# A change to a kernel

A Trainium2 kernel in raw Bass. Each change is traced through the code before it is run; then its result is given, and at the end why.

## The inputs

From the reference program:

~~~python
D_MODEL = 1024
BATCH = 1
SEQ = 256
DEPTH = 2
EPS = 1e-6
ROPE_THETA = 500000.0
Q_BLOCK = 128
D_FF = 2816
NEG_BIG = -1e30
FORCE_SCORE = 1e9
A_HEADS = 6
A_Q_RANK = 192
A_KV_RANK = 128
A_NOPE = 64
A_ROPE = 32
A_V = 64
B_HEADS = 6
B_KV_GROUPS = 2
B_HPG = B_HEADS // B_KV_GROUPS
B_DH = 64
B_ROT = B_DH // 4
CMP_LEN = 32
CMP_STRIDE = 16
SLC_LEN = 64
SLC_TOPN = 16
WINDOW = 512
C_HEADS = 4
C_DH = 32
C_ROT = C_DH // 4
MIX_WIDTH = A_HEADS * A_V + B_HEADS * B_DH + C_HEADS * 2 * C_DH
A_COLS = A_Q_RANK + A_KV_RANK + A_ROPE
B_COLS = B_HEADS * B_DH + 6 * B_KV_GROUPS * B_DH + 3 * B_HEADS
C_COLS = 3 * C_HEADS * 2 * C_DH
IN_COLS = A_COLS + B_COLS + C_COLS
DEPTH_2 = 1
D_MIX = 2 * D_MODEL
D_SSD = D_MIX // 2
D_SC = D_MIX - D_SSD
SSD_HEADDIM = 64
SSD_HEADS = D_SSD // SSD_HEADDIM
SSD_GROUPS = 4
SSD_HPG = SSD_HEADS // SSD_GROUPS
SSD_STATE = 128
SSD_CONV = 4
D_XBC = D_SSD + 2 * SSD_GROUPS * SSD_STATE
CHUNK = 128
SC_GROUPS = 16
SC_CONV = 3
N_META = 16
TOP_K = 2
def setup_inputs(seed=0):
    out = dict(first_inputs(seed))
    for name, value in second_inputs(seed + 1).items():
        if name != "x":
            out[name + "_2"] = value
    return out
def setup_inputs(seed=0):
    import zlib
    import numpy as np
    out = dict(_drawn_inputs(seed))
    spreads = {}
    factors = {'mla_q_norm': 6.252,
     'mla_kv_norm': 6.299,
     'nsa_pe_k': 5.56,
     'diff_sub_norm': 3.485,
     'ssd_conv_b_2': 2.965,
     'ssd_norm_2': 3.706,
     'sc_norm_2': 3.328,
     'norm_ffn_2': 3.145,
     'router_group_b_2': 4.363,
     'router_expert_b_2': 4.185,
     'norm_final_2': 2.833}
    for name, (base, spread) in spreads.items():
        noise = np.random.default_rng([zlib.crc32(name.encode()), seed]).standard_normal(out[name].shape)
        drawn = base * np.exp(spread * noise) if base else spread * noise
        out[name] = jnp.asarray(drawn.astype(out[name].dtype))
    for name, factor in factors.items():
        out[name] = (out[name] * factor).astype(out[name].dtype)
    return out
~~~

## The kernel

This version passes the check below. Parts that the changes do not touch are left out, as marked.

~~~python
from contextlib import ExitStack
import numpy as np
import concourse.bass as bass
from concourse import mybir
F32 = mybir.dt.float32
F32R = mybir.dt.float32r
BF16 = mybir.dt.bfloat16
I32 = mybir.dt.int32
ALU = mybir.AluOpType
ACT = mybir.ActivationFunctionType
AX = mybir.AxisListType.X
P = 128
D = 1024
KT = D // P
# ... lines 15 to 23 left out
PROJ_UNITS = 9
# ... lines 25 to 43 left out
HEADS = 26
# ... lines 45 to 49 left out
K_ID = _take(128)
# ... lines 51 to 54 left out
K_MASK = _take(128)
# ... lines 56 to 98 left out
        self.sem, self.names, self.next = sem, list(names), 0
    def inc(self, name):
        assert self.names[self.next % len(self.names)] == name, (name, self.names[self.next % len(self.names)])
        self.next += 1
        return 1
    def at(self, name, round_=0):
        return round_ * len(self.names) + (self.names.index(name) + 1)
def build(nc, a, out):
    ctx = ExitStack()
    with ctx:
# ... lines 109 to 117 left out
        UH = sb("UH", [P, KT, TT], F32R)
# ... lines 119 to 125 left out
        K = sb("K", [P, K_COLS])
        GC = sb("GC", [P, 96])
        CW = sb("CW", [P, 104])
        eps = sb("eps", [P, 1])
# ... lines 130 to 140 left out
        YS = sb("YS", [P, 2, 12])
# ... lines 142 to 147 left out
        psum = ctx.enter_context(nc.psum_tensor("psum", [P, 8, 512], F32))
        parts = {"one": arena, "two": arena, "moe": arena}
        def own(part, name, shape, dt=F32):
            size = 4
            for s in shape[1:]:
                size *= s
            if dt == BF16:
                size //= 2
            t = nc.alloc_sbuf_tensor_at(name, shape, dt, offset=parts[part])
            parts[part] += (size + 31) // 32 * 32
            return t
# ... lines 159 to 182 left out
        VA = own("one", "VA", [P, 2, 384])
        VB = own("one", "VB", [P, 2, 512])
        STACK = own("one", "STACK", [P, 2, 2, T])
        H1 = own("one", "H1", [64, 2, 30])
        KCMP = own("one", "KCMP", [P, 32])
# ... lines 188 to 207 stand in the diff
        OCAT = TMP[:, :, :].rearrange("p k t -> p (k t)")[:, 0:2 * D].rearrange("p (t d) -> p t d", t=2)
        XIN = PROJ[:, 0:8, :].rearrange("p k t -> p (k t)").rearrange("p (t d) -> p t d", t=2)
        UNH = own("two", "UNH", [P, KT, TT], F32R)
        UNL = own("two", "UNL", [P, KT, TT], F32R)
        YH_AT = parts["two"]
# ... lines 213 to 233 left out
        DTX = own("two", "DTX", [P, 8, 48])
# ... lines 235 to 313 left out
        stacks_in = [sem(f"stacks_in_{n}") for n in "kv"]
# ... lines 315 to 332 left out
        def unit_ready(pe, g, c):
            pe.wait_ge(unit_low, 3 * g + (c + 4))
# ... lines 335 to 364 left out
        def late_std_act(act, i):
            act.wait_ge(stat, i + 1)
            act.activation(STD[:, SEQ], psum[:, 6, SEQ], ACT.Sqrt, scale=1.0 / D, bias=eps[:, :]).then_inc(std, 1)
# ... lines 368 to 380 left out
        def mlp_sp(sp, l, g, c0, wg, wu, wd, small=False):
# ... lines 382 to 402 left out
        def mlp_pe(pe, f, i, g, c0, u=U1):
# ... lines 404 to 444 left out
        def mlp_act(act, f, i, g, c0, trig=False):
# ... lines 446 to 460 left out
            if trig:
# ... lines 462 to 465 left out
                act.activation(COS[:, :, :], COS[:, :, :], ACT.Sin, scale=-1.0, bias=quarter[:, :]).then_inc(tables, 1)
# ... lines 467 to 481 left out
        def mlp_dve(dve, f, i, g, c0, vectors=False):
            def gate(g_, c, bank=G_BANK):
# ... lines 484 to 506 left out
            gate(g, c0 + 2, G_BANK_1)
# ... lines 508 to 522 left out
            with dve.Fori(2, STEPS - 1) as it:
                split_low(dve, g + it, c0 + 1)
                gate(g + it, c0 - 1)
# ... lines 526 to 531 left out
            gate(g, c0 + 3 * last - 1)
# ... lines 533 to 536 left out
        def mlp_residual(dve, f, g, c, i=None, gain=None):
# ... lines 538 to 541 left out
                    dve.wait_ge(unit_used, used(g, c))
                dve.scalar_tensor_tensor(out=X[:, 2 * j:2 * j + 2, SEQ], in0=two(psum[:, j, :]), scalar=0.5,
                                         in1=X[:, 2 * j:2 * j + 2, SEQ], op0=ALU.mult, op1=ALU.add).then_inc(x_ready, 1)
                if gain is not None and j:
                    late_low(dve, i, j - 1, gain)
# ... lines 547 to 555 stand in the diff
                + ([f"e{h + 3}"] if h < HEADS - 2 else [])
        def dve_pair(p, mid=()):
            h = 2 * p
            return ([f"m{h + 2}", f"m{h + 3}"] if h < HEADS - 2 else []) + [*mid, f"ev{p}"] \
# ... lines 560 to 579 stand in the diff
        C1 = MLP_UNITS
        C2 = C1 + PROJ_UNITS
        C3 = C2 + OUT_UNITS
        C_A, C_NSA, C_C = 96 ** -0.5, 64 ** -0.5, 32 ** -0.5
        ROTS = [(slice(QB0, QB1 + 1), slice(0, 2), 1), (slice(QB2, KC + 1), slice(2, 4), 1),
# ... lines 585 to 589 left out
        T_BANK, O_BANK = 6, 7
# ... lines 591 to 593 left out
        OUT_OF = {k: (u, m) for u, tiles in enumerate(OUT_TILES) for m, k in enumerate(tiles)}
# ... lines 595 to 637 left out
        def mixer_sp(sp, l, g):
# ... lines 639 to 656 left out
            def stacks(n, src):
                for gq in range(2):
                    r = slice(gq * 64, gq * 64 + 64)
                    sp.dma_start(STACK[0:64, n, gq, :], src[r, :]).then_inc(stacks_in[n], 16)
                    sp.dma_start(STACK[64:128, n, gq, 0:T - 1], src[r, 1:T]).then_inc(stacks_in[n], 16)
# ... lines 662 to 669 left out
            for j, (first, second) in enumerate(((B_KC, B_KC + P), (C_Q, C_Q + P), (C_Q + 256, C_Q + 384), (C_Q + 512, C_Q + 640),
# ... lines 671 to 676 left out
                elif j == 5:
# ... lines 678 to 681 left out
                    sp.dma_start(KA[ROPE, 1:6, :], KA[ROPE, 0:1, :].to_broadcast([32, 5, T])).then_inc(keys_copied, 16)
                    sp.wait_ge(AM.sem, AM.at("uq2", l))
# ... lines 684 to 706 left out
        def mixer_pe(pe, l, g, i):
# ... lines 708 to 731 left out
            def first_half(j):
                unit_ready(pe, g, C1 + j)
                if j - 2 in TOKEN_UNITS:
                    pe.wait_ge(AM.sem, AM.at("vb_c", l))
                elif j >= 2:
                    pe.wait_ge(DM.sem, DM.at(f"p{j - 2}", l))
                half_unit(j, 0)
            def second_half(j):
                half_unit(j, 1).then_inc(unit_used, 1)
            def unit(j):
                first_half(j)
                second_half(j)
            def score(h, t):
# ... lines 745 to 748 left out
                return pe.matmul(psum[:, b, P:3 * P], q[:, P:2 * P], k, start=False, stop=True, skip_group_check=True)\
                         .then_inc(PM.sem, PM.inc(f"s{h}"))
# ... lines 751 to 753 left out
            def pair_scores(h):
                for t in range(2):
                    score(h, t)
                    score(h + 1, t)
# ... lines 758 to 764 stand in the diff
                if h % 2 == 0 and h:
                    pe.wait_ge(DM.sem, DM.at(f"ev{h // 2 - 1}", l))
                _, _, v, c, _ = head_of(h)
                d = (h % 2) * P
                pe.matmul(psum[:, O_BANK, d:d + 64], PT[:, 0:P], v[:, 0, c:c + 64], start=(h % 2 == 0), stop=True, skip_group_check=True)
                pe.matmul(psum[:, O_BANK, d + 64:d + P], PT[:, P:2 * P], v[:, 0, c:c + 64], start=False, stop=False,
# ... lines 771 to 776 stand in the diff
                    pe.wait_ge(DM.sem, DM.at("m5", l))
                    pair_scores(6)
                elif h < 4:
                    scores(h + 2)
                values(h)
            def pair_begin(p):
                h = 2 * p
                transposed(h)
                if h < HEADS - 2:
                    pe.wait_ge(DM.sem, DM.at(f"m{h + 1}", l))
                    pair_scores(h + 2)
                values(h)
            def feature_tile(k):
                for t in range(2):
                    mm = pe.transpose(psum[:, O_BANK, T + t * P:T + t * P + P], OCAT[:, t, k * P:k * P + P], K[:, K_ID])
                mm.then_inc(PM.sem, PM.inc(f"ot{k}"))
            def tokens_to_features(tiles, bank):
                for n, k in enumerate(tiles):
                    for t in range(2):
                        mm = pe.transpose(psum[:, bank, n * T + t * P:n * T + t * P + P], OCAT[:, t, k * P:k * P + P], K[:, K_ID])
                return mm
            def out_part(k, ds_):
                u, m = OUT_OF[k]
                s = (C2 + u) % 3
                for d in ds_:
                    w = slice(m * D + d * P, m * D + d * P + P)
                    mm = mm3(pe, psum[:, d // 2, (d % 2) * T:(d % 2 + 1) * T], high[s][:, w], low[s][:, w],
                             UH[:, k, SEQ], UL[:, k, SEQ], start=(k == 0 and d % 2 == 0), stop=True)
                    if k == 5 and d % 2 and d < KT - 1:
                        mm.then_inc(PM.sem, PM.inc(f"x{d // 2}"))
                if ds_[-1] == KT - 1 and m == len(OUT_TILES[u]) - 1:
                    mm.then_inc(unit_used, 1)
            def out_tile(k, low_mark, ds_=range(KT)):
                u, m = OUT_OF[k]
                if m == 0:
                    unit_ready(pe, g, C2 + u)
                pe.wait_ge(DM.sem, DM.at(low_mark, l))
                out_part(k, ds_)
            opening_unit()
            unit_ready(pe, g, C1 + 1)
# ... lines 817 to 820 left out
            pe.wait_ge(AM.sem, AM.at("sq", l))
# ... lines 822 to 827 left out
            mm.then_inc(PM.sem, PM.inc("stat"))
# ... lines 829 to 832 left out
            for rows, n in ((slice(0, P), 0), (slice(0, 64), 1)):
                for h in range(6):
                    mm = pe.matmul(psum[0:96, 4 + h // 2, (h % 2) * T:(h % 2 + 1) * T], WUQ[rows, n, h * 96:h * 96 + 96],
                                   CQN[rows, n, :], start=(n == 0 and h % 2 == 0), stop=(n == 1), skip_group_check=True)
                    if n and h % 2:
                        mm.then_inc(PM.sem, PM.inc(f"uq{h // 2}"))
            unit(4)
            for h in range(6):
                if h % 2 == 0:
                    pe.wait_ge(AM.sem, AM.at(f"uq{h // 2}", l))
                mm = pe.matmul(psum[0:64, 4 + h // 2, (h % 2) * T:(h % 2 + 1) * T], WUKV[:, h * 128:h * 128 + 64],
                               CQN[:, 2, :], start=(h % 2 == 0), stop=True, skip_group_check=True)
            mm.then_inc(PM.sem, PM.inc("nope"))
            unit(5)
            pe.wait_ge(AM.sem, AM.at("nope", l))
# ... lines 848 to 850 left out
            mm.then_inc(PM.sem, PM.inc("mla_v"))
# ... lines 852 to 861 left out
            mm.then_inc(PM.sem, PM.inc("h1"))
            first_half(6)
            pe.wait_ge(AM.sem, AM.at("mla_v", l))
# ... lines 865 to 874 left out
            mm.then_inc(PM.sem, PM.inc("kv_cmp"))
            second_half(6)
            head(2)
            head(3)
            pe.wait_ge(AM.sem, AM.at("kv", l))
            for t in range(2):
                mm = pe.transpose(psum[:, 3, t * P:t * P + P], PROJ[:, CQ1, t * P:t * P + P], K[:, K_ID])
            mm.then_inc(PM.sem, PM.inc("gate_t"))
            first_half(7)
            pe.wait_ge(AM.sem, AM.at("gate", l))
# ... lines 885 to 889 left out
            mm.then_inc(PM.sem, PM.inc("s_cmp"))
            head(4)
            head(5)
            second_half(7)
            pe.wait_ge(DM.sem, DM.at("p_cmp", l))
            for n in range(4):
# ... lines 896 to 934 stand in the diff
            feature_tile(7)
            transposed(19)
            out_tile(6, "low6")
            pe.wait_ge(DM.sem, DM.at("low7", l))
            values(19)
            pair_begin(10)
            feature_tile(3)
            transposed(21)
            out_tile(7, "low7")
            pe.wait_ge(DM.sem, DM.at("low3", l))
            values(21)
            pair_begin(11)
            pe.wait_ge(DM.sem, DM.at("tile4", l))
            feature_tile(4)
            transposed(23)
            out_tile(3, "low3")
            pe.wait_ge(DM.sem, DM.at("low4", l))
            values(23)
            pair_begin(12)
            transposed(25)
            unit_ready(pe, g, C2 + 4)
            out_part(4, range(0, 4))
            values(25)
            out_part(4, range(4, 6))
            pe.wait_ge(DM.sem, DM.at("tile5", l))
            tokens_to_features((5,), T_BANK).then_inc(PM.sem, PM.inc("ot5"))
            out_part(4, range(6, KT))
            out_tile(5, "low5")
        def mixer_act(act, l, g):
            def high_of(n):
                split_high(act, g, C1 + n, UNIT if n < PROJ_UNITS else OUT_WIDTH[n - PROJ_UNITS] if n < PROJ_UNITS + OUT_UNITS else UNIT)
# ... lines 966 to 972 stand in the diff
                act.wait_ge(PM.sem, PM.at(f"t{h}", l))
                act.activation(PT[:, :], psum[:, T_BANK, 0:384], ACT.Copy).then_inc(AM.sem, AM.inc(f"pt{h}"))
            def token_values(j, mark, col):
                act.wait_ge(unit_used, used(g, C1 + j))
                for t in range(2):
                    ins = act.activation(VB[:, t, col:col + 256], psum[:, PROJ_BANK[j], t * 256:t * 256 + 256], ACT.Copy,
                                         scale=RSC[:, t:t + 1])
                ins.then_inc(AM.sem, AM.inc(mark))
            def head(h):
                probabilities(h)
                if h:
                    weights(h + 1)
            def feature_high(k):
                act.wait_ge(PM.sem, PM.at(f"ot{k}", l))
                act.activation(UH[:, k, SEQ], psum[:, O_BANK, T:2 * T], ACT.Copy).then_inc(AM.sem, AM.inc(f"high{k}"))
            def out_high(mark, ready, k0, n, bank):
                act.wait_ge(PM.sem, PM.at(ready, l))
                act.activation(UH[:, k0:k0 + n, SEQ], psum[:, bank, 0:n * T].rearrange("p (k t) -> p k t", k=n), ACT.Copy)\
                   .then_inc(AM.sem, AM.inc(mark))
            high_of(3)
            act.wait_ge(DM.sem, DM.at("p1", l))
            act.activation(CQN[:, :, :], PROJ[:, 0:3, :], ACT.Square).then_inc(AM.sem, AM.inc("sq"))
            high_of(4)
            act.wait_ge(PM.sem, PM.at("stat", l))
            act.activation(RTMP[:, 0:T], psum[:, 7, 0:T], ACT.Sqrt, scale=1.0 / 192, bias=eps[:, :])
            act.activation(RTMP[:, T:2 * T], psum[:, 7, T:2 * T], ACT.Sqrt, scale=1.0 / 128, bias=eps[:, :])\
               .then_inc(AM.sem, AM.inc("std"))
            high_of(5)
            act.wait_ge(DM.sem, DM.at("lam_in", l))
            act.activation(LAM[:, 2:4], LAM[:, 0:2], ACT.Exp).then_inc(AM.sem, AM.inc("lam"))
            high_of(6)
            for n in range(3):
                act.wait_ge(PM.sem, PM.at(f"uq{n}", l))
                act.activation(QA[:, 2 * n:2 * n + 2, :], two(psum[0:96, 4 + n, :]), ACT.Copy).then_inc(AM.sem, AM.inc(f"uq{n}"))
            high_of(7)
            act.wait_ge(PM.sem, PM.at("nope", l))
            for n in range(3):
                ins = act.activation(KA[0:64, 2 * n:2 * n + 2, :], two(psum[0:64, 4 + n, :]), ACT.Copy)
            ins.then_inc(AM.sem, AM.inc("nope"))
            act.wait_ge(PM.sem, PM.at("mla_v", l))
            for t in range(2):
                ins = act.activation(VA[:, t, :], psum[:, 6 + t, 0:384], ACT.Copy)
            ins.then_inc(AM.sem, AM.inc("mla_v"))
            weights(0)
            weights(1)
            act.wait_ge(PM.sem, PM.at("h1", l))
            act.activation(H1[:, :, :], psum[0:64, 3, 0:128].rearrange("p (n f) -> p n f", n=2)[:, :, 0:30], ACT.Exp, scale=-1.0)\
               .then_inc(AM.sem, AM.inc("h1e"))
# ... lines 1021 to 1023 left out
            act.wait_ge(PM.sem, PM.at("kv_cmp", l))
# ... lines 1025 to 1031 left out
            ins.then_inc(AM.sem, AM.inc("kv"))
            head(2)
            head(3)
            token_values(6, "vb_c", 256)
            act.wait_ge(PM.sem, PM.at("gate_t", l))
            act.activation(GSIG[:, :, :], psum[:, 3, 0:T].rearrange("p (t f) -> p t f", t=2)[:, :, 96:114], ACT.Exp, scale=-1.0)\
               .then_inc(AM.sem, AM.inc("gate"))
            high_of(9)
            head(4)
            act.wait_ge(DM.sem, DM.at("s_cmp", l))
            act.activation(PCMP[:, :, :], PCMP[:, :, :], ACT.Exp).then_inc(AM.sem, AM.inc("e_cmp"))
            head(5)
            weights(7)
# ... lines 1045 to 1070 stand in the diff
            act.wait_ge(DM.sem, DM.at("sub_sq", l))
            act.activation(DST[:, 8:16], DST[:, 0:8], ACT.Sqrt, scale=1.0 / 64, bias=eps[:, :])\
               .then_inc(AM.sem, AM.inc("sub_std"))
            probabilities(15)
            weights(17)
            probabilities(16)
            high_of(12)
            weights(18)
            feature_high(6)
            probabilities(17)
            weights(19)
            probabilities(18)
            weights(20)
            feature_high(7)
            probabilities(19)
            weights(21)
            probabilities(20)
            high_of(13)
            weights(22)
            feature_high(3)
            probabilities(21)
            weights(23)
            probabilities(22)
            high_of(14)
            weights(24)
            feature_high(4)
            probabilities(23)
            weights(25)
            probabilities(24)
            high_of(15)
            probabilities(25)
            out_high("high5", "ot5", 5, 1, T_BANK)
        def mixer_dve(dve, l, g, i):
# ... lines 1104 to 1109 left out
            def rotated(n):
                _, tiles, table = ROTS[n]
                dve.wait_ge(swapped[n], (64 if table == 1 else 128) * (l + 1))
                dve.tensor_tensor(SWAP[n], SWAP[n], SIN[:, table:table + 1, :].to_broadcast([P, 2, T]), ALU.mult)
                dve.drain()
                dve.wait_ge(LM.sem, LM.at(f"cos{n}", l))
# ... lines 1116 to 1138 stand in the diff
                dve.drain()
                dve.wait_ge(PM.sem, PM.at(f"o{2 * p + 1}", l))
                if p < 3:
                    dve.tensor_tensor(OCAT[:, :, p * P:p * P + P].rearrange("p t (m d) -> p m t d", m=2), values, factors, ALU.mult)\
                       .then_inc(DM.sem, DM.inc(f"ev{p}"))
                    return
# ... lines 1145 to 1153 stand in the diff
                if p % 2 == 0:
                    ins.then_inc(DM.sem, DM.inc(f"tile{(p - 8) // 2 + 3}"))
            def head(h):
                if h % 2:
                    weigh(h // 2)
                maxima(h + 2)
                if h % 2:
                    evacuate(h // 2)
            def pair_begin(p):
                weigh(p)
                if 2 * p < HEADS - 2:
                    maxima(2 * p + 2)
                    maxima(2 * p + 3)
            def feature_low(k):
                dve.wait_ge(AM.sem, AM.at(f"high{k}", l))
                dve.tensor_tensor(UL[:, k, SEQ], psum[:, O_BANK, T:2 * T], UH[:, k, SEQ].bitcast(F32), ALU.subtract)\
                   .then_inc(DM.sem, DM.inc(f"low{k}"))
            def out_low(mark, ready, k0, n, bank):
                dve.wait_ge(AM.sem, AM.at(ready, l))
                dve.tensor_tensor(UL[:, k0:k0 + n, SEQ], psum[:, bank, 0:n * T].rearrange("p (k t) -> p k t", k=n),
                                  UH[:, k0:k0 + n, SEQ].bitcast(F32), ALU.subtract).then_inc(DM.sem, DM.inc(mark))
# ... lines 1175 to 1178 left out
            dve.wait_ge(AM.sem, AM.at("std", l))
            dve.wait_ge(small_in, SMALLS * 16 * (l + 1))
            dve.tensor_copy(RSC[:, :], psum[:, 3, 0:2])
            dve.reciprocal(RTMP[:, :], RTMP[:, :])
# ... lines 1183 to 1193 left out
            dve.tensor_reduce(LAM[:, 0:2], RTMP[:, 0:64].rearrange("p (n f) -> p n f", n=2), AX, ALU.add)\
# ... lines 1195 to 1210 left out
            dve.wait_ge(AM.sem, AM.at("lam", l))
# ... lines 1212 to 1219 left out
            dve.wait_ge(LM.sem, LM.at("qcos", l))
            dve.tensor_tensor(QA[ROPE, :, :], QCOS[ROPE, :, :], QX[ROPE], ALU.add).then_inc(DM.sem, DM.inc("ra"))
            for n in range(2):
                dve.wait_ge(stacks_in[n], 64 * (l + 1))
                st = STACK[:, n, :, :].rearrange("p g (c s) -> p s g c", s=16)
                for half in range(2):
                    ins = dve.tensor_tensor(BLK[:, n, 8 * half:8 * half + 8, :, :], st[:, 0:16:2, :, half:half + 15],
                                            PE2[:, n, 8 * half:8 * half + 8].unsqueeze(2).unsqueeze(3).to_broadcast([P, 8, 2, 15]),
# ... lines 1228 to 1231 left out
            maxima(0)
            maxima(1)
            rotated(2)
            low_of(8)
            dve.wait_ge(AM.sem, AM.at("h1e", l))
            dve.tensor_scalar(H1[:, :, :], H1[:, :, :], 1.0, None, ALU.add).then_inc(DM.sem, DM.inc("h1a"))
            dve.drain()
            dve.reciprocal(H1[:, :, :], H1[:, :, :])
# ... lines 1240 to 1248 left out
            dve.wait_ge(AM.sem, AM.at("gate", l))
            dve.tensor_scalar(GSIG[:, :, :], GSIG[:, :, :], 1.0, None, ALU.add)
            dve.drain()
            dve.reciprocal(GSIG[:, :, :], GSIG[:, :, :])
            cmp_flat = PCMP[:, :, :].rearrange("p n c -> p (n c)")
            dve.wait_ge(PM.sem, PM.at("s_cmp", l))
# ... lines 1255 to 1259 left out
            dve.tensor_tensor(PCMP[:, :, :], PCMP[:, :, :], CSUM[:, :].unsqueeze(2).to_broadcast([P, 12, 32]), ALU.subtract)\
               .then_inc(DM.sem, DM.inc("s_cmp"))
            head(4)
            dve.wait_ge(AM.sem, AM.at("e_cmp", l))
            dve.tensor_reduce(CSUM[:, :], PCMP[:, :, :], AX, ALU.add)
            dve.drain()
            dve.tensor_tensor(cmp_flat, cmp_flat, K[:, K_CMP01], ALU.mult).then_inc(DM.sem, DM.inc("p_cmp"))
# ... lines 1267 to 1281 stand in the diff
                                        psum[:, 2 + gq, 0:384].rearrange("p (t j d) -> p t j d", t=2, j=3),
# ... lines 1283 to 1298 stand in the diff
            dve.drain()
            dve.tensor_reduce(DST[:, 0:8].rearrange("p (h t) -> p h t", h=4), squares_of, AX, ALU.add)\
               .then_inc(DM.sem, DM.inc("sub_sq"))
            dve.wait_ge(AM.sem, AM.at("sub_std", l))
            dve.reciprocal(DST[:, 16:24], DST[:, 8:16])
            dve.drain()
            dve.tensor_scalar(DST[:, 16:24], DST[:, 16:24], LAM[:, 6:7], None, ALU.mult)
            dve.drain()
            dve.tensor_tensor(DIFF[:, :, :, :], DIFF[:, :, :, :],
                              DST[:, 16:24].rearrange("p (h t) -> p h t", h=4).unsqueeze(3).to_broadcast([P, 4, 2, 64]), ALU.mult)
            dve.drain()
            dve.tensor_tensor(OCAT[:, :, 768:1024].rearrange("p t (h d) -> p h t d", h=4), DIFF[:, :, :, :],
                              SUBN[:, :].unsqueeze(1).unsqueeze(1).to_broadcast([P, 4, 2, 64]), ALU.mult)\
               .then_inc(DM.sem, DM.inc("o_diff"))
            evacuate(7)
            pair_begin(8)
            low_of(12)
            feature_low(6)
            evacuate(8)
            pair_begin(9)
            feature_low(7)
            evacuate(9)
            pair_begin(10)
            low_of(13)
            feature_low(3)
            evacuate(10)
            pair_begin(11)
            low_of(14)
            feature_low(4)
            evacuate(11)
            pair_begin(12)
            low_of(15)
            evacuate(12)
            dve.drain().then_inc(mixer_free, 1)
            out_low("low5", "high5", 5, 1, T_BANK)
            gain = layer_gain(32, l)
            for j in range(4):
                if j < 3:
                    dve.wait_ge(PM.sem, PM.at(f"x{j}", l))
# ... lines 1338 to 1345 left out
        def mixer_pool(pool, l):
# ... lines 1347 to 1357 left out
            for n in range(3):
                pool.wait_ge(AM.sem, AM.at(f"uq{n}", l))
                ins = pool.tensor_tensor(QCOS[ROPE, 2 * n:2 * n + 2, :], QA[ROPE, 2 * n:2 * n + 2, :],
                                         COS[ROPE, 0:1, :].to_broadcast([32, 2, T]), ALU.mult)
            ins.then_inc(LM.sem, LM.inc("qcos"))
# ... lines 1363 to 1673 left out
        def hybrid_act(act):
# ... lines 1675 to 1688 left out
            act.activation(MSS[0:META, 1:2], MSS[0:META, 0:1], ACT.Sqrt, scale=1.0 / D, bias=eps[0:META, :]).then_inc(BM.sem, BM.inc("m_std"))
            act.activation(WDTH[:, :, :], WDT[:, :, :], ACT.Copy).then_inc(BM.sem, BM.inc("wdt_h"))
            act.wait_ge(QM.sem, QM.at("stat"))
            act.activation(STD[:, SEQ], psum[:, 6, 0:T], ACT.Sqrt, scale=1.0 / D, bias=eps2[:, :]).then_inc(BM.sem, BM.inc("std"))
# ... lines 1693 to 1702 left out
            act.activation(SG[:, 0, 0:T], psum[:, 5, 0:T], ACT.Sqrt, scale=1.0 / D, bias=eps[:, :]).then_inc(BM.sem, BM.inc("std0"))
# ... lines 1704 to 1709 left out
            for j in range(8):
# ... lines 1711 to 1721 left out
                if j == 4:
                    act.wait_ge(EM.sem, EM.at("dt_abs"))
                    act.activation(DTX[:, 3, :], DTX[:, 3, :], ACT.Exp, scale=-1.0).then_inc(BM.sem, BM.inc("dt_exp"))
                    act.activation(ROWS2[:, 1, :], ROWS2[:, 1, :], ACT.Exp).then_inc(BM.sem, BM.inc("a_exp"))
# ... lines 1726 to 1736 left out
            def decay_exp(n, gq):
                act.wait_ge(QM.sem, QM.at(f"l{n}{gq}"))
                for r in range(4):
                    h = gq * 4 + r
                    ins = act.activation(MT[:, h, :], psum[:, L_B[n][gq], r * P:(r + 1) * P], ACT.Exp,
                                         bias=DTX[:, 3, n * 16 + h:n * 16 + h + 1])
                ins.then_inc(BM.sem, BM.inc(f"lt{n}{gq}"))
            def y_std(n):
# ... lines 1745 to 1748 left out
                for gq in range(4):
                    act.activation(XDT[:, gq * 256:gq * 256 + 256], YTOK[:, gq * 256:gq * 256 + 256], ACT.Square,
                                   accum_out=YS[:, n - 1, gq:gq + 1])
# ... lines 1752 to 1773 left out
            for i in range(12):
# ... lines 1775 to 1785 left out
                if i == 1:
# ... lines 1787 to 1789 left out
                    act.activation(DTX[:, 6, :], DTX[:, 7, :], ACT.Exp).then_inc(BM.sem, BM.inc("decays"))
# ... lines 1791 to 1843 left out
        def hybrid_dve(dve):
            dve.memset(DTX[:, :, :], 0.0)
            dve.wait_ge(BM.sem, BM.at("m_std"))
            dve.reciprocal(MSS[0:META, 2:3], MSS[0:META, 1:2]).then_inc(EM.sem, EM.inc("m_r"))
# ... lines 1848 to 1850 left out
            dve.reciprocal(RSTD[:, SEQ], STD[:, SEQ]).then_inc(EM.sem, EM.inc("rs"))
# ... lines 1852 to 1871 left out
            dve.reciprocal(H[:, 0, 0:T], SG[:, 0, 0:T]).then_inc(EM.sem, EM.inc("rstd0"))
            split_low(dve, G2, 5)
            split_low(dve, G2, 6)
            for j in range(8):
# ... lines 1876 to 1887 left out
                if j == 1:
                    dve.wait_ge(QM.sem, QM.at("dt"))
                    dve.tensor_tensor(DTX[0:16, 0, 0:16], psum[0:16, 6, 0:16], ROWS2[0:16, 0, :], ALU.add)
                    dve.tensor_tensor(DTX[:, 0, 16:48].rearrange("p (n h) -> p n h", n=2), psum[:, 6, 16:48].rearrange("p (n h) -> p n h", n=2),
                                      ROWS2[:, 0:1, :].to_broadcast([P, 2, 16]), ALU.add).then_inc(EM.sem, EM.inc("dt_raw"))
# ... lines 1893 to 1896 left out
                if j == 5:
                    dve.wait_ge(HM.sem, HM.at("dt_s"))
                    dve.reciprocal(DTX[:, 4, :], DTX[:, 4, :]).then_inc(EM.sem, EM.inc("dt_r"))
# ... lines 1900 to 2046 left out
        def hybrid_pool(pool):
# ... lines 2048 to 2055 left out
            pool.tensor_tensor(X[:, :, SEQ], X[:, :, SEQ], H[:, 0:1, 0:T].to_broadcast([P, KT, T]), ALU.mult).then_inc(HM.sem, HM.inc("res"))
# ... lines 2057 to 2166 left out
        def first_loads_sp(sp):
            sp.wait_ge(ssd_over, 1)
            sp.dma_start(GAINL[:, :], a["norm_final_2"].to_broadcast([P, D])).then_inc(gains_in, 16)
            for unit in list(expert_order())[0:5]:
                expert_load(sp, 0, *unit)
        def expert_sp(sp):
            order = list(expert_order())
            def load_some(q, group, units):
                g = G2 + q * (PASS_UNITS // 3)
                for unit in units:
                    sp.wait_ge(unit_low, 3 * g + (EU + unit_of(*unit) - RAWS + 4))
# ... lines 2178 to 2205 left out
        def router_act(act):
# ... lines 2207 to 2217 left out
            act.activation(RS[:, 2:4], RS[:, 0:2], ACT.Sqrt, scale=1.0 / D, bias=eps[:, :]).then_inc(BM.sem, BM.inc("u_std"))
# ... lines 2219 to 2221 left out
            act.activation(RT[:, :, 24:28], RT[:, :, 24:28], ACT.Exp).then_inc(BM.sem, BM.inc("g_exp"))
# ... lines 2223 to 2227 left out
            act.activation(RT[:, :, 84:85], RT[:, :, 84:85], ACT.Exp).then_inc(BM.sem, BM.inc("t_exp"))
# ... lines 2229 to 2443 left out
        def expert_act(act):
# ... lines 2445 to 2485 left out
            for n in range(2):
# ... lines 2487 to 2489 left out
                act.activation(RS[:, 2 + n:3 + n], SS[:, n, 0:1], ACT.Sqrt, scale=1.0 / D, bias=eps[:, :]).then_inc(final_sq, 1)
# ... lines 2491 to 2574 left out
        def start_sp(sp):
            sp.dma_start(K[:, K_INV], a["constants"][:, K_INV]).then_inc(angles_in, 16)
            sp.dma_start(POS_I[:, :], a["positions"].to_broadcast([P, T])).then_inc(angles_in, 16)
            sp.dma_start(K[:, K_ID], a["constants"][:, K_ID]).then_inc(identity_in, 16)
            sp.dma_start(XIN, a["x"].rearrange("(t p) d -> p t d", p=P)).then_inc(inputs_in, 16)
        SMALLS2 = 9
        def start_small_sp(sp):
# ... lines 2582 to 2584 left out
            for n, name in enumerate(("dt_bias_2", "A_log_2", "D_skip_2")):
                sp.dma_start(ROWS2[:, n, :], a[name].to_broadcast([P, 16])).then_inc(small2_in, 16)
            sp.dma_start(WR[:, :, 0:4], a["router_group_w_2"].rearrange("(k p) f -> p k f", p=P)).then_inc(small2_in, 16)
            sp.dma_start(WR[:, :, 4:20], a["router_expert_w_2"].rearrange("(k p) f -> p k f", p=P)).then_inc(small2_in, 16)
            sp.dma_start(RB20[:, 0:4], a["router_group_b_2"].to_broadcast([P, 4])).then_inc(small2_in, 16)
            sp.dma_start(RB20[:, 4:20], a["router_expert_b_2"].to_broadcast([P, 16])).then_inc(small2_in, 16)
# ... lines 2591 to 2778 left out
~~~

## The check

Each version is built for the chip and then run in the instruction-level simulator with its race detector on. The run must end, and the outputs must be finite and agree with the reference within bounds. A version can fail by a data race, a semaphore race, a deadlock, NaN or inf, wrong values, a read of memory that it has not written, or a refusal by the build. The simulator fills memory that was never written with NaN and refuses most reads of bytes that still belong to an earlier tile.

## Change 1, to the kernel above

~~~diff
--- before.py
+++ after.py
@@ -188,20 +188,23 @@
         VBLK = own("one", "VBLK", [96, 2, 192])
         GSIG = own("one", "GSIG", [P, 2, 18])
         CSUM = own("one", "CSUM", [P, 12])
-        MX = own("one", "MX", [P, 2, 3])
+        MX = own("one", "MX", [P, 4, 3])
         SUMS = own("one", "SUMS", [P, HEADS, 2])
         COEF = own("one", "COEF", [P, 12])
         LAM = own("one", "LAM", [P, 8])
         DST = own("one", "DST", [P, 24])
+        INV = own("one", "INV", [P, 4, 2, 2])
+        RATIO = own("one", "RATIO", [P, 4, 2])
         SWAP = [(SG, H)[n % 2][:, :, 0:T] for n in range(5)]
         KX = STD[:, META:TT]
         QX = ROT[:, 4:10, :]
         proj = PROJ[:, :, :].rearrange("p k t -> p (k t)")
         DIFF = proj[:, QB0 * T:QB0 * T + 512].rearrange("p (h t d) -> p h t d", h=4, t=2)
         qcos = QCOS[:, :, :].rearrange("p h t -> p (h t)")
-        PROB = qcos[:, 0:768].rearrange("p (b q) -> p b q", b=2)
-        PT = qcos[:, 768:1152]
-        OTMP = qcos[:, 1152:1408]
+        PROB = qcos.rearrange("p (b q) -> p b q", b=4)
+        stack = STACK[:, :, :, :].rearrange("p n g t -> p (n g t)")
+        PT = stack[:, 0:384]
+        OTMP = stack[:, 384:640]
         BLK = WUQ[:, :, :].rearrange("p n f -> p (n f)")[:, 0:960].rearrange("p (n j g c) -> p n j g c", n=2, j=16, g=2)
         PCMP = CQN[:, :, :].rearrange("p n t -> p (n t)")[:, 0:384].rearrange("p (n c) -> p n c", n=12)
         PCT = WUKV[0:96, 0:512].rearrange("p (n q) -> p n q", n=4)
@@ -547,9 +550,10 @@
             if gain is not None:
                 late_low(dve, i, 3, gain)
         SINGLES, PAIRS = 6, range(3, HEADS // 2)
-        def pe_pair(p, after_o=(), fill=()):
+        def pe_pair(p, after_o=(), lead=(), fill=()):
             h = 2 * p
-            return [f"t{h}"] + ([f"s{h + 2}", f"s{h + 3}"] if h < HEADS - 2 else []) + [f"o{h}", *after_o, f"t{h + 1}", *fill, f"o{h + 1}"]
+            return [*lead] + ([f"s{h + 2}", f"s{h + 3}"] if lead else []) + [f"t{h}"] \
+                + ([f"s{h + 2}", f"s{h + 3}"] if h < HEADS - 2 and not lead else []) + [f"o{h}", *after_o, f"t{h + 1}", *fill, f"o{h + 1}"]
         def act_pair(p, mid=(), late=()):
             h = 2 * p
             return [f"pt{h}"] + ([f"e{h + 2}"] if h < HEADS - 2 else []) + [*mid, f"pt{h + 1}", *late] \
@@ -560,20 +564,27 @@
                 + ([f"tile{(p - 8) // 2 + 3}"] if p in (8, 10, 12) else [])
         pe_marks = Marks(sem("mixer_pe"), ["stat", "uq0", "uq1", "uq2", "nope", "mla_v", "s0", "s1",
                                            "h1", "t0", "s2", "o0", "t1", "s3", "o1", "kv_cmp", "t2", "s4", "o2", "t3", "s5", "o3",
-                                           "gate_t", "s_cmp", "t4", "s6", "s7", "o4", "t5", "o5", "t_cmp"]
-                         + pe_pair(3) + ["o_cmp"] + pe_pair(4) + pe_pair(5, (), ("ot012",)) + pe_pair(6) + pe_pair(7)
+                                           "gate_t", "s_cmp", "t4", "s6", "s7", "o4", "t5", "o5", "t_cmp",
+                                           "s8", "s9", "t6",
+                                           "s10", "s11", "o6", "ot01", "o_cmp", "ot2", "t8",
+                                           "s12", "s13", "o8", "t10",
+                                           "s14", "s15", "o10", "t12",
+                                           "s16", "s17", "o12", "t14", "o14", "t15", "o15"]
                          + pe_pair(8, ("ot6",)) + pe_pair(9, ("ot7",)) + pe_pair(10, ("ot3",)) + pe_pair(11, ("ot4",)) + pe_pair(12)
                          + ["ot5", "x0", "x1", "x2"])
         act_marks = Marks(sem("mixer_act"), ["sq", "std", "lam", "uq0", "uq1", "uq2", "nope", "mla_v", "e0", "e1", "h1e", "pt0", "pt1", "e2",
-                                             "kv", "pt2", "e3", "pt3", "e4", "vb_c", "gate", "pt4", "e5", "e_cmp", "pt5", "e6", "e7", "t_cmp"]
-                          + act_pair(3) + act_pair(4) + ["pt10", "vb_b", "e12", "pt11", "high01", "high2", "e13"] + act_pair(6)
-                          + act_pair(7, ("sub_std",)) + act_pair(8, ("high6",)) + act_pair(9, ("high7",)) + act_pair(10, ("high3",))
+                                             "kv", "pt2", "e3", "pt3", "e4", "vb_c", "gate", "pt4", "e5", "e_cmp", "pt5", "e6", "e7", "t_cmp",
+                                             "e8", "e9", "vb_b", "pt6", "high01", "e10", "pt8", "high2", "e11",
+                                             "e12", "pt10", "e13", "e14", "pt12", "e15", "pt14", "e16", "sub_std", "pt15", "e17"]
+                          + act_pair(8, ("high6",)) + act_pair(9, ("high7",)) + act_pair(10, ("high3",))
                           + act_pair(11, ("high4",)) + act_pair(12) + ["high5"])
         dve_marks = Marks(sem("mixer_dve"), ["p0", "p1", "cqn", "lam_in", "p2", "p3", "kpe", "rot1", "rot0", "p4", "ra", "blocks", "p5",
                                              "m0", "m1", "rot2", "h1a", "h1", "m2", "m3", "ev0", "rot3", "m4", "m5", "ev1", "s_cmp",
-                                             "m6", "p_cmp", "m7", "ev2", "p7"]
-                          + dve_pair(3) + dve_pair(4, ("cmp_out",)) + dve_pair(5, ("rot4", "low01", "low2")) + dve_pair(6)
-                          + dve_pair(7, ("sub_sq", "o_diff")) + dve_pair(8, ("low6",)) + dve_pair(9, ("low7",)) + dve_pair(10, ("low3",))
+                                             "m6", "p_cmp", "m7", "ev2", "p7",
+                                             "m8", "c3", "m9", "m10", "c4", "m11", "ev3", "low01", "cmp_out", "low2",
+                                             "m12", "c5", "m13", "rot4", "ev4", "m14", "c6", "m15", "ev5",
+                                             "m16", "m17", "ev6", "sub_sq", "o_diff", "ev7"]
+                          + dve_pair(8, ("low6",)) + dve_pair(9, ("low7",)) + dve_pair(10, ("low3",))
                           + dve_pair(11, ("low4",)) + dve_pair(12) + ["low5"])
         pool_marks = Marks(sem("mixer_pool"), ["cos0", "cos1", "qcos", "cos2", "cos3", "cos4"])
         PM, AM, DM, LM = pe_marks, act_marks, dve_marks, pool_marks
@@ -758,7 +769,13 @@
             def transposed(h):
                 pe.wait_ge(AM.sem, AM.at("pt0" if h == 1 else f"e{h}", l))
                 for n in range(3):
-                    mm = pe.transpose(psum[:, T_BANK, n * P:n * P + P], PROB[:, h % 2, n * P:n * P + P], K[:, K_ID])
+                    mm = pe.transpose(psum[:, T_BANK, n * P:n * P + P], PROB[:, h % 4, n * P:n * P + P], K[:, K_ID])
+                mm.then_inc(PM.sem, PM.inc(f"t{h}"))
+            def joined(p):
+                h = 2 * p
+                pe.wait_ge(DM.sem, DM.at(f"c{p}", l))
+                for n in range(3):
+                    mm = pe.transpose(psum[:, T_BANK, n * P:n * P + P], PROB[:, h % 4, n * P:n * P + P], K[:, K_ID])
                 mm.then_inc(PM.sem, PM.inc(f"t{h}"))
             def values(h):
                 pe.wait_ge(AM.sem, AM.at(f"pt{h}", l))
@@ -771,6 +788,9 @@
                           skip_group_check=True)
                 pe.matmul(psum[:, O_BANK, d + 64:d + P], PT[:, 2 * P:3 * P], v[:, 1, c:c + 64], start=False, stop=True,
                           skip_group_check=True).then_inc(PM.sem, PM.inc(f"o{h}"))
+            def next_scores(h):
+                pe.wait_ge(DM.sem, DM.at(f"m{h - 1}", l))
+                pair_scores(h)
             def head(h):
                 transposed(h)
                 if h == 4:
@@ -896,39 +916,47 @@
                 mm = pe.transpose(psum[0:96, 2, n * P:n * P + P],
                                   PCMP[:, 3 * n:3 * n + 3, :].rearrange("p j c -> p (j c)"), K[:, K_ID])
             mm.then_inc(PM.sem, PM.inc("t_cmp"))
-            pair_begin(3)
-            transposed(7)
-            first_half(8)
-            values(7)
+            next_scores(8)
+            unit(8)
+            joined(3)
+            next_scores(10)
+            values(6)
+            pe.wait_ge(DM.sem, DM.at("p7", l))
+            tokens_to_features((0, 1), 1).then_inc(PM.sem, PM.inc("ot01"))
             pe.wait_ge(AM.sem, AM.at("t_cmp", l))
             for n in range(4):
                 mm = pe.matmul(psum[:, 2 + n // 2, (n % 2) * 192:(n % 2) * 192 + 192], PCT[:, n, :], VBLK[:, n // 2, :],
                                start=(n % 2 == 0), stop=True, skip_group_check=True)
             mm.then_inc(PM.sem, PM.inc("o_cmp"))
-            pair_begin(4)
-            transposed(9)
-            second_half(8)
-            values(9)
-            pair_begin(5)
-            transposed(11)
             pe.wait_ge(AM.sem, AM.at("vb_b", l))
-            tokens_to_features((0, 1), 0)
-            tokens_to_features((2,), 1).then_inc(PM.sem, PM.inc("ot012"))
-            values(11)
+            tokens_to_features((2,), 0).then_inc(PM.sem, PM.inc("ot2"))
+            joined(4)
+            next_scores(12)
+            values(8)
+            out_tile(0, "cmp_out", range(4, KT))
+            pe.wait_ge(DM.sem, DM.at("low2", l))
+            out_part(0, range(0, 2))
+            joined(5)
             pe.wait_ge(DM.sem, DM.at("rot4", l))
-            pair_begin(6)
-            transposed(13)
-            out_tile(0, "low2")
-            values(13)
-            pair_begin(7)
+            next_scores(14)
+            values(10)
+            out_part(0, range(2, 4))
+            out_part(1, range(0, 4))
+            joined(6)
+            next_scores(16)
+            values(12)
+            transposed(14)
+            out_part(1, range(4, 6))
+            values(14)
             transposed(15)
-            out_tile(1, "low2")
+            out_part(1, range(6, KT))
+            out_tile(2, "low2", range(0, 3))
             values(15)
             pair_begin(8)
             pe.wait_ge(DM.sem, DM.at("o_diff", l))
             feature_tile(6)
             transposed(17)
-            out_tile(2, "low2")
+            out_part(2, range(3, KT))
             pe.wait_ge(DM.sem, DM.at("low6", l))
             values(17)
             pair_begin(9)
@@ -966,7 +994,7 @@
             def weights(h):
                 act.wait_ge(DM.sem, DM.at(f"m{h}", l))
                 for t, (c0, c1) in enumerate(((0, P), (P, 3 * P))):
-                    ins = act.activation(PROB[:, h % 2, c0:c1], PROB[:, h % 2, c0:c1], ACT.Exp, bias=MX[:, h % 2, t:t + 1],
+                    ins = act.activation(PROB[:, h % 4, c0:c1], PROB[:, h % 4, c0:c1], ACT.Exp, bias=MX[:, h % 4, t:t + 1],
                                          scale=-1.0, accum_out=SUMS[:, h, t:t + 1])
                 ins.then_inc(AM.sem, AM.inc(f"e{h}"))
             def probabilities(h):
@@ -1045,26 +1073,22 @@
             act.wait_ge(PM.sem, PM.at("t_cmp", l))
             act.activation(PCT[:, :, :], psum[0:96, 2, :].rearrange("p (n q) -> p n q", n=4), ACT.Copy)\
                .then_inc(AM.sem, AM.inc("t_cmp"))
-            probabilities(6)
             high_of(10)
             weights(8)
-            probabilities(7)
             weights(9)
+            token_values(8, "vb_b", 0)
+            probabilities(6)
+            out_high("high01", "ot01", 0, 2, 1)
+            weights(10)
             probabilities(8)
-            weights(10)
-            probabilities(9)
+            out_high("high2", "ot2", 2, 1, 0)
             weights(11)
+            weights(12)
             probabilities(10)
-            token_values(8, "vb_b", 0)
-            weights(12)
-            probabilities(11)
-            out_high("high01", "ot012", 0, 2, 0)
-            out_high("high2", "ot012", 2, 1, 1)
             weights(13)
-            probabilities(12)
             high_of(11)
             weights(14)
-            probabilities(13)
+            probabilities(12)
             weights(15)
             probabilities(14)
             weights(16)
@@ -1116,23 +1140,37 @@
                 dve.tensor_tensor(ROT[:, tiles, :], ROT[:, tiles, :], SWAP[n], ALU.add).then_inc(DM.sem, DM.inc(f"rot{n}"))
             def maxima(h):
                 b = 4 + h % 2
-                dve.wait_ge(PM.sem, PM.at(f"t{h - 2}" if h >= 7 and h % 2 else f"s{h}", l))
-                dve.tensor_copy(MX[:, h % 2, 2:3], eps[:, :])
+                dve.wait_ge(PM.sem, PM.at(f"s{h}", l))
+                dve.tensor_copy(MX[:, h % 4, 2:3], eps[:, :])
                 for t, (c0, c1, m0) in enumerate(((0, P, K_MASK.start), (P, 3 * P, K_ZERO.start))):
-                    ins = dve.tensor_tensor_reduce(out=PROB[:, h % 2, c0:c1], in0=psum[:, b, c0:c1], in1=K[:, m0:K_MASK.stop],
+                    ins = dve.tensor_tensor_reduce(out=PROB[:, h % 4, c0:c1], in0=psum[:, b, c0:c1], in1=K[:, m0:K_MASK.stop],
                                                    scale=-head_of(h)[4], scalar=3e38, op0=ALU.add, op1=ALU.min,
-                                                   accum_out=MX[:, h % 2, t:t + 1])
+                                                   accum_out=MX[:, h % 4, t:t + 1])
                 ins.then_inc(DM.sem, DM.inc(f"m{h}"))
             def weigh(p):
                 dve.wait_ge(AM.sem, AM.at(f"e{2 * p + 1}", l))
                 dve.reciprocal(SUMS[:, 2 * p:2 * p + 2, :], SUMS[:, 2 * p:2 * p + 2, :])
                 dve.drain()
-                if 3 <= p < 7:
-                    dve.tensor_scalar(SUMS[:, 2 * p + 1, :], SUMS[:, 2 * p + 1, :], LAM[:, 5:6], None, ALU.mult)
                 if p >= 7:
                     kind, n = sparse_of(2 * p)
                     gates = GSIG[:, :, 3 * n + 1 + kind:3 * n + 11 + kind:9].rearrange("p t m -> p m t")
                     dve.tensor_tensor(SUMS[:, 2 * p:2 * p + 2, :], SUMS[:, 2 * p:2 * p + 2, :], gates, ALU.mult)
+            def joined(p):
+                h, n = 2 * p, p - 3
+                dve.wait_ge(AM.sem, AM.at(f"e{h + 1}", l))
+                dve.reciprocal(INV[:, n, :, :], SUMS[:, h:h + 2, :])
+                dve.drain()
+                dve.scalar_tensor_tensor(out=RATIO[:, n, :], in0=SUMS[:, h, :], scalar=LAM[:, 5:6], in1=INV[:, n, 1, :],
+                                         op0=ALU.mult, op1=ALU.mult)
+                dve.drain()
+                for t, (c0, c1) in enumerate(((0, P), (P, 3 * P))):
+                    ins = dve.scalar_tensor_tensor(out=PROB[:, h % 4, c0:c1], in0=PROB[:, (h + 1) % 4, c0:c1], scalar=RATIO[:, n, t:t + 1],
+                                                   in1=PROB[:, h % 4, c0:c1], op0=ALU.mult, op1=ALU.add)
+                ins.then_inc(DM.sem, DM.inc(f"c{p}"))
+            def difference(p):
+                dve.wait_ge(PM.sem, PM.at(f"o{2 * p}", l))
+                dve.tensor_tensor(DIFF[:, p - 3, :, :], psum[:, O_BANK, 0:P].rearrange("p (t d) -> p t d", t=2),
+                                  INV[:, p - 3, 0, :].unsqueeze(2).to_broadcast([P, 2, 64]), ALU.mult).then_inc(DM.sem, DM.inc(f"ev{p}"))
             def evacuate(p):
                 values = psum[:, O_BANK, 0:T].rearrange("p (m t d) -> p m t d", m=2, t=2)
                 factors = SUMS[:, 2 * p:2 * p + 2, :].unsqueeze(3).to_broadcast([P, 2, 2, 64])
@@ -1145,9 +1183,6 @@
                 scaled = OTMP[:, :].rearrange("p (m t d) -> p m t d", m=2, t=2)
                 dve.tensor_tensor(scaled, values, factors, ALU.mult).then_inc(DM.sem, DM.inc(f"ev{p}"))
                 dve.drain()
-                if p < 7:
-                    dve.tensor_tensor(DIFF[:, p - 3, :, :], scaled[:, 0, :, :], scaled[:, 1, :, :], ALU.add)
-                    return
                 _, n = sparse_of(2 * p)
                 o = OCAT[:, :, 384 + n * P:384 + n * P + P].rearrange("p t (m d) -> p m t d", m=2)
                 ins = dve.tensor_tensor(o, o, scaled, ALU.add)
@@ -1267,15 +1302,19 @@
             dve.reciprocal(CSUM[:, :], CSUM[:, :])
             head(5)
             projected(7)
-            pair_begin(3)
+            maxima(8)
+            joined(3)
+            maxima(9)
             low_of(10)
             for gq in range(2):
                 c = slice(gq * 6, gq * 6 + 6)
                 dve.tensor_tensor(COEF[:, c].rearrange("p (t j) -> p t j", t=2), CSUM[:, c].rearrange("p (t j) -> p t j", t=2),
                                   GSIG[:, :, gq * 9:gq * 9 + 9:3], ALU.mult)
-            evacuate(3)
-            pair_begin(4)
-            dve.drain()
+            maxima(10)
+            joined(4)
+            maxima(11)
+            difference(3)
+            out_low("low01", "high01", 0, 2, 1)
             dve.wait_ge(PM.sem, PM.at("o_cmp", l))
             for gq in range(2):
                 ins = dve.tensor_tensor(OCAT[:, :, 384:768].rearrange("p t (j g d) -> p t j g d", j=3, g=2)[:, :, :, gq, :],
@@ -1283,16 +1322,21 @@
                                         COEF[:, gq * 6:gq * 6 + 6].rearrange("p (t j) -> p t j", t=2).unsqueeze(3).to_broadcast([P, 2, 3, 64]),
                                         ALU.mult)
             ins.then_inc(DM.sem, DM.inc("cmp_out"))
-            evacuate(4)
-            pair_begin(5)
+            out_low("low2", "high2", 2, 1, 0)
+            maxima(12)
+            joined(5)
+            maxima(13)
             rotated(4)
-            out_low("low01", "high01", 0, 2, 0)
-            out_low("low2", "high2", 2, 1, 1)
-            evacuate(5)
-            pair_begin(6)
+            difference(4)
+            maxima(14)
+            joined(6)
+            maxima(15)
+            difference(5)
             low_of(11)
-            evacuate(6)
-            pair_begin(7)
+            maxima(16)
+            weigh(7)
+            maxima(17)
+            difference(6)
             squares_of = RTMP[:, :].rearrange("p (h t d) -> p h t d", h=4, t=2)
             dve.drain()
             dve.tensor_tensor(squares_of, DIFF[:, :, :, :], DIFF[:, :, :, :], ALU.mult)
~~~

### Trace

1. The hunks, in order.
- Buffers: `MX` goes from two to four slots. `INV` [P,4,2,2] and `RATIO` [P,4,2] are new. `PROB` becomes four slots over all of `qcos`. `PT` and `OTMP` move into `STACK`.
- `pe_pair` gains `lead`, and the PE, ACT and DVE mark lists are rewritten for pairs 3 to 7.
- PE: `transposed` uses slot `h % 4`; `joined` and `next_scores` are new; pairs 3 to 7 are rescheduled, touching banks 0 to 7.
- ACT: `weights` uses `h % 4`; pt7, pt9, pt11 and pt13 go; `vb_b`, `high01` and `high2` move.
- DVE: `maxima` waits only for `s{h}`; `joined` and `difference` are new; the LAM multiply and the `p < 7` branch go; a `dve.drain()` before `o_cmp` goes; the order of pairs 3 to 7 changes.

2. Sizes. The old layout used `qcos` to column 1408, and Pool writes tiles 0 to 5 of width 256, so `QCOS` has 1536 columns and four slots take 384 each. `STACK` has 2·2·256 = 1024 floats. `PT` takes 0:384 and `OTMP` 384:640. Growth in part one is 32 + 64 + 32 = 128 bytes, and the total cannot be formed.

3. Does `PT` overwrite `STACK` data still needed? The blocks instructions on DVE read `STACK`, then `maxima(0)` increments m0. ACT's first `PT` write waits for t0, which follows e0, which follows `act.wait_ge(DM.sem, DM.at("m0"))`. The reads are over. For the next layer's stack DMAs, the SP waits stand in lines left out. The last `PT` and `OTMP` uses precede `dve.drain().then_inc(mixer_free, 1)`.

4. Are `PROB` slots 2 and 3 free of `QCOS` data? The sum marked `ra` reads `QCOS` on DVE after `LM.at("qcos")`. `maxima(2)` and `maxima(3)` come later on DVE, with `dve.drain()` calls in between, so they follow both the Pool write and the DVE read.

5. PE marks against code. After t_cmp the calls give s8 s9, unit(8) with no mark, t6, s10 s11, o6, ot01, o_cmp, ot2, t8, s12 s13, o8, t10, s14 s15, o10, t12, s16 s17, o12, t14, o14, t15, o15. The list reads the same. `pe_pair(8, ("ot6",))` with an empty `lead` gives t16 s18 s19 o16 ot6 t17 o17, as before.

6. ACT marks: e8 e9 vb_b pt6 high01 e10 pt8 high2 e11 e12 pt10 e13 (high_of(11)) e14 pt12 e15 pt14 e16 sub_std pt15 e17, equal to the list. DVE: m8 c3 m9 m10 c4 m11 ev3 low01 cmp_out low2 m12 c5 m13 rot4 ev4 m14 c6 m15 ev5 m16 m17 ev6 sub_sq o_diff ev7, also equal. The `inc` assertion holds on the printed lines.

7. Can slots of `PROB` be rewritten too early, now that `maxima` waits for `s{h}` alone? First trip: m4 takes slot 0, and t0 precedes s4 on PE. m8 takes slot 0 and t4 precedes s8; m9 takes slot 1 after t5. m10 takes slot 2, and s10 is issued after t6. m11 takes slot 3, which held head 7; its last reader is DVE's own `joined(3)`. m12 follows t8, m14 follows t10, m16 follows t12. m13, m15 and m17 follow joined(4), joined(5) and joined(6). m18 and m19 follow t14 and t15; m20 and m21 follow t16 and t17. The Trainium skill's TensorE page, on issue and packing, says matmuls complete in program order, so the later score's increment covers the earlier transpose's read.

8. `MX` slots: the reader is ACT's exp of head h−4. m8 comes after t4, which waited for e4. m10 and m11 come after `joined(3)` waited for e7. m12 and m13 follow e9, m14 and m15 follow e11, m16 and m17 follow e13. m18 and m19 follow t14 and t15, which waited for e14 and e15.

9. Is the algebra kept? Before, DIFF = P0V/S0 + L·P1V/S1, with L = `LAM[:, 5:6]`. Now RATIO = S0·L·(1/S1), PROB0 += RATIO·PROB1 per row half t, and `difference` multiplies by 1/S0. This is equal if both heads use one V. The old code summed `scaled[:, 0]` and `scaled[:, 1]`, but V's choice for the odd head sits in `head_of`, left out. With `C_HEADS = 4`, eight maps in heads 6 to 13 and four values of width 64, sharing is what differential attention means. `SUMS` rows for these pairs stay raw.

10. Does DVE read its own results too soon? The Trainium skill's VectorE page warns that a same-engine read after write needs more than queue order. `joined` puts `dve.drain()` after INV and after RATIO. The in-place `out`/`in1` addresses are identical. `difference(3)` reads INV after the drains of `joined(4)`. For `COEF`, the removed drain is replaced by the two inside `joined(4)`, which stand between its write and the cmp_out product. DIFF to squares keeps its drain.

11. Bank 7 and bank 6. `values(8)` waits for ev3, `values(10)` for ev4, `values(12)` for ev5, `values(14)` for ev6. Each even head opens with start and fills columns 0:128, the only ones `difference` reads. `joined(4)` rewrites bank 6 after `values(6)` waited for pt6; t14 follows pt12 and t15 follows pt14. `PT` is rewritten by ACT only after the next transpose, issued after the value matmuls.

12. Bank 1 receives ot01 before the explicit vb_b wait. Could unit 8 or 7 still be read there? `pe.wait_ge(DM.sem, DM.at("p7", l))` covers unit 7. `values(6)` waited for pt6, which ACT issues after vb_b, so unit 8 is covered too. Its OCAT tiles come from ev0 and ev1, earlier than p7. `high01` overwrites UH tiles 0 and 1, which unit(8) reads; ot01 comes after unit(8) on PE.

13. Output banks. Tile 0 over d = 4..7 writes banks 2 and 3 after cmp_out, DVE's last read there. d = 0, 1 write bank 0 after low2; d = 2, 3 write bank 1 after low01, which precedes cmp_out. Tile 0 opens each bank before tile 1 adds. `out_part(1, ...)` has no `unit_ready`. That is right if tiles 0 and 1 share out unit 0. OUT_TILES is left out; with such a pair the single increment falls at tile 1, d = 7, after all slices of tile 0. Tile 2 splits 0..2 and 3..7, with at most one increment.

14. Deadlock walk. c3 needs e7, already issued before t_cmp. s10 needs m9; c4 needs e9, which needs m9. pt6 needs t6 and unit 8 used. low2 needs high2, behind pt8, which needs t8 after c4; DVE has issued c4 by then. Middle: s14 needs m13 and rot4, and neither needs s14. ev4 needs o8. c6 needs e13. high_of(11) needs unit 8 used. Last: e15 needs pt12, from t12 after c6. m17 needs s17. ev6 needs o12. pt15 needs sub_sq, which needs ev6. ev7 needs o15. No cycle closes.

15. Operands. `difference` has one PSUM input and one SBUF input. The `scalar_tensor_tensor` inputs all start at partition 0 in SBUF, with [P,1] fp32 scalars. These are legal.

16. Weighing. No printed line yields a fault. The riskiest new access is `maxima(10)` rewriting slot 2, closed by s10 being issued after `joined(3)` on PE; next is `out_part(1, ...)`, which rests on an unseen tile grouping. The forecast is that the version should pass.

Verdict before the run: it passes the check (chance of passing: 84 in 100).

### Result

The version passed the check. It also gave the right result on a Trainium2 chip.

## Why change 1 passed

A near version failed with a data race:

~~~text
RaceCondition: Single-core race (core 0)
WRITE(UH) without proper synchronization with prior op READ(UH) which is PE instruction #2170, but this WRITE is only synchronized with PE instructions through #2168.
Prior Instruction I-2579 :  PE Matmult out=[dt.float32@psum_set+256:[[4096, 128], [1, 256]]] in=[dt.float32r@unit_low2_set:[[2048, 128], [1, 256]], dt.float32r@UH_set+144:[[2176, 128], [1, 128]]] start_tensor_calc=False stop_tensor_calc=False tile_size=(128, 128) tile_position=(0, 0) 
[cut]
~~~

From that version to this one (the hunks that bear on the fault; 7 others are left out):

~~~diff
--- before.py
+++ after.py
@@ -918,8 +918,10 @@
             mm.then_inc(PM.sem, PM.inc("t_cmp"))
             next_scores(8)
-            first_half(8)
+            unit(8)
             joined(3)
             next_scores(10)
             values(6)
+            pe.wait_ge(DM.sem, DM.at("p7", l))
+            tokens_to_features((0, 1), 1).then_inc(PM.sem, PM.inc("ot01"))
             pe.wait_ge(AM.sem, AM.at("t_cmp", l))
             for n in range(4):
@@ -927,19 +929,18 @@
                                start=(n % 2 == 0), stop=True, skip_group_check=True)
             mm.then_inc(PM.sem, PM.inc("o_cmp"))
-            pe.wait_ge(DM.sem, DM.at("p7", l))
-            tokens_to_features((0, 1), 1).then_inc(PM.sem, PM.inc("ot01"))
-            second_half(8)
-            feature_tile(2)
+            pe.wait_ge(AM.sem, AM.at("vb_b", l))
+            tokens_to_features((2,), 0).then_inc(PM.sem, PM.inc("ot2"))
             joined(4)
             next_scores(12)
             values(8)
-            pe.wait_ge(AM.sem, AM.at("vb_b", l))
-            out_tile(0, "low2", range(0, 6))
+            out_tile(0, "cmp_out", range(4, KT))
+            pe.wait_ge(DM.sem, DM.at("low2", l))
+            out_part(0, range(0, 2))
             joined(5)
             pe.wait_ge(DM.sem, DM.at("rot4", l))
             next_scores(14)
             values(10)
-            out_part(0, range(6, KT))
-            out_tile(1, "low2", range(0, 4))
+            out_part(0, range(2, 4))
+            out_part(1, range(0, 4))
             joined(6)
             next_scores(16)
~~~

The most breakable place is the reuse of `UH`. Unit 8, the last of the `PROJ_UNITS = 9`, still reads its tiles, while ACT's `out_high("high01", "ot01", 0, 2, 1)`, whose own wait is for `ot01`, overwrites tiles 0 and 1. That wait covers those reads only if the mark follows every matmul of unit 8 that reads tiles 0 and 1. Here PE runs `unit(8)` before `tokens_to_features((0, 1), 1)`, and the Trainium skill's TensorE page says matmuls complete in program order, so `ot01` also covers those reads.

The near version issued `first_half(8)`, then `ot01`, then `second_half(8)`. Its message names a READ of `UH_set+144` over 128 columns with output at `psum_set+256`. The row of 2176 is 8 × 272, so 144 is 16 meta columns plus 128: tile 0, second token half, which matches `second_half(8)`. The unordered WRITE is likely `high01`, since the message does not name its instruction. Its synchronization reaches PE #2168 and the read is #2170, which fits a wait met by `ot01` just before that half.

The deciding rule comes from code and message: a mark orders only work issued before it. The version passed the simulator and gave the right result on a chip.

The trace in hindsight. The forecast was right. Step 12 decided it: "`high01` overwrites UH tiles 0 and 1, which unit(8) reads; ot01 comes after unit(8) on PE" is exactly the order that the near version lacked. Step 16 ranked `maxima(10)` as riskiest, though the near version broke at `UH`.

Steps resting on left-out lines include 3 (SP waits), 9 (V of the odd head), 13 (`OUT_TILES`, including the "one increment" for tile 2) and 14 (what `high_of(11)` waits for). The pass on the simulator and the right chip result leave no sign of trouble in any of them, but the grouping in `OUT_TILES` stays unprinted.

To carry over. When a projection unit is split around a mark that lets another engine overwrite part of its input buffer, check that every matmul reading the overwritten tiles is issued before the instruction carrying the mark, or that the other engine also waits for a later increment that covers them, such as the unit's `unit_used`.
